# A change to a kernel

A Trainium2 kernel in Tile for eight cores. Each change is traced through the code before it is run; then its result is given, and at the end why.

## The inputs

From the reference program:

~~~python
D_MODEL = 1024
BATCH = 1
SEQ = 2048
DEPTH = 1
DA_HEADS = 4
DA_HEAD_DIM = 64
DA_V_DIM = 2 * DA_HEAD_DIM
DA_WIDTH = DA_HEADS * DA_V_DIM
QK_WIDTH = DA_HEADS * 2 * DA_HEAD_DIM
FT_GROUPS = 4
FT_GROUP_DIM = 128
FT_WIDTH = FT_GROUPS * FT_GROUP_DIM
MIX_WIDTH = DA_WIDTH + FT_WIDTH
IN_PROJ_WIDTH = 2 * QK_WIDTH + DA_WIDTH + FT_WIDTH
D_FF = 2816
CONV_WIDTH = 3
Q_BLOCK = 128
EPS = 1e-6
SUBLN_EPS = 1e-5
kernel_name = "hybrid_diffattn_fnet_convffn_encoder"
_drawn_inputs = setup_float32
def setup_float32(seed: int = 0) -> dict:
    key = jax.random.key(0)
    ks = jax.random.split(key, 16)
    f32 = jnp.float32
    nrm = lambda k, shape, s: (jax.random.normal(k, shape, f32) * s)
    return {
        "x": jax.random.normal(ks[0], (BATCH, SEQ, D_MODEL), f32),
        "g_mix": 1.0 + nrm(ks[1], (DEPTH, D_MODEL), 0.02),
        "w_in": nrm(ks[2], (DEPTH, D_MODEL, IN_PROJ_WIDTH), D_MODEL ** -0.5),
        "lambda_q1": nrm(ks[3], (DEPTH, DA_HEAD_DIM), 0.1),
        "lambda_k1": nrm(ks[4], (DEPTH, DA_HEAD_DIM), 0.1),
        "lambda_q2": nrm(ks[5], (DEPTH, DA_HEAD_DIM), 0.1),
        "lambda_k2": nrm(ks[6], (DEPTH, DA_HEAD_DIM), 0.1),
        "g_subln": 1.0 + nrm(ks[7], (DEPTH, DA_V_DIM), 0.02),
        "w_ft": nrm(ks[8], (DEPTH, FT_GROUPS, FT_GROUP_DIM, FT_GROUP_DIM), FT_GROUP_DIM ** -0.5),
        "w_out": nrm(ks[9], (DEPTH, MIX_WIDTH, D_MODEL), MIX_WIDTH ** -0.5),
        "g_ffn": 1.0 + nrm(ks[10], (DEPTH, D_MODEL), 0.02),
        "w_up": nrm(ks[11], (DEPTH, D_MODEL, 2 * D_FF), D_MODEL ** -0.5),
        "w_conv": nrm(ks[12], (DEPTH, CONV_WIDTH, 2 * D_FF), CONV_WIDTH ** -0.5),
        "b_conv": nrm(ks[13], (DEPTH, 2 * D_FF), 0.01),
        "w_down": nrm(ks[14], (DEPTH, D_FF, D_MODEL), D_FF ** -0.5),
        "g_final": 1.0 + nrm(ks[15], (D_MODEL,), 0.02),
    }
def setup_float32(seed=0):
    import zlib
    import numpy as np
    out = dict(_drawn_inputs(seed))
    spreads = {}
    factors = {'lambda_q1': 4.03,
     'lambda_k1': 2.924,
     'lambda_q2': 8.0,
     'g_subln': 5.391,
     'g_ffn': 4.649,
     'b_conv': 8.0,
     'g_final': 2.864}
    for name, (base, spread) in spreads.items():
        noise = np.random.default_rng([zlib.crc32(name.encode()), seed]).standard_normal(out[name].shape)
        drawn = base * np.exp(spread * noise) if base else spread * noise
        out[name] = __import__('jax').numpy.asarray(drawn.astype(out[name].dtype))
    for name, factor in factors.items():
        out[name] = (out[name] * factor).astype(out[name].dtype)
    return out
def setup_inputs():
    return {k: jnp.asarray(v).astype(jnp.bfloat16) for k, v in setup_float32(0).items()}
~~~

## The kernel

This version passes the check below.

~~~python
from contextlib import ExitStack
import numpy as np
import ml_dtypes
import concourse.bass as bass
from concourse import mybir
from concourse.replica_groups import get_cc_xor_peer_info
BF = mybir.dt.bfloat16
F32 = mybir.dt.float32
ACT = mybir.ActivationFunctionType
ALU = mybir.AluOpType
AX = mybir.AxisListType
S, D, H, DFF = 2048, 1024, 4, 2816
T = S // 8
NP = DFF // 128
CH = [(0, 6), (6, 12), (12, 18), (18, 22)]
DEPTH = 3
SAFE = 36.0
MB = 15 * 128
LAMBDA_INIT = 0.2
def input_shard_spec():
    return {}
def _classes():
    return [(list(range(1, 1025, 2)), 8), (list(range(0, 1025, 4)), 4), (list(range(2, 1025, 4)), 4)]
def _consts():
    bf = ml_dtypes.bfloat16
    c = {}
    c["ident"] = np.eye(128, dtype=np.float32).astype(bf)
    sel = np.zeros((128, 2), np.float32)
    sel[127, 0] = 1.0
    sel[0, 1] = 1.0
    c["sel"] = sel.astype(bf)
    ch = np.arange(128)[:, None].astype(np.float64)
    cs = np.zeros((128, 256))
    cs[:, 0:65] = np.cos(2 * np.pi * ch * np.arange(65)[None] / 128) / 512.0
    cs[:, 193:256] = np.sin(2 * np.pi * ch * np.arange(1, 64)[None] / 128) / 512.0
    c["cs"] = cs.astype(np.float32).astype(bf)
    parts = []
    for ks, nt in _classes():
        n = np.arange(128 * nt, dtype=np.int64)[:, None]
        ang = 2 * np.pi * ((n * np.array(ks, dtype=np.int64)[None]) % S) / S
        t = np.stack([np.cos(ang), np.sin(ang)]).reshape(2, nt, 128, len(ks))
        parts.append(t.transpose(0, 2, 1, 3).reshape(2, 128, -1))
    c["seq"] = np.ascontiguousarray(np.concatenate(parts, axis=2)).astype(np.float32).astype(bf)
    rt = np.zeros((128, 128), np.float32)
    rt[0, 0] = 1.0
    rt[64, 64] = 1.0
    for kk in range(1, 64):
        rt[kk, kk] = 1.0
        rt[128 - kk, kk] = 1.0
        rt[128 - kk, 64 + kk] = 1.0
        rt[kk, 64 + kk] = -1.0
    c["rt"] = rt.astype(bf)
    t = np.arange(S)
    lo, hi = (t % 128).astype(np.float64), (t // 128).astype(np.float64)
    kr = np.zeros((4, S))
    kr[0], kr[1], kr[2], kr[3] = 1.0, 1.0, hi, lo
    c["krows"] = kr.astype(np.float32).astype(bf)
    qr = np.zeros((4, 2, 4, S))
    tp = np.zeros((4, 128, 31 * 128))
    dist = np.abs(np.arange(31 * 128)[None, :] - MB - np.arange(128)[:, None])
    for h in range(4):
        sl = 2.0 ** (-8.0 * (h + 1) / 4) * 8.0
        for s, sg in ((0, 1.0), (1, -1.0)):
            qr[h, s, 0] = -sg * sl * 128 * hi
            qr[h, s, 1] = -sg * sl * lo
            qr[h, s, 2] = sg * sl * 128
            qr[h, s, 3] = sg * sl
        tp[h] = np.exp(-sl / 8.0 * dist)
    c["qrows"] = qr.astype(np.float32).astype(bf)
    c["toep"] = tp.astype(np.float32).astype(bf)
    pc = np.zeros((8, 128, 8), np.float32)
    for r in range(8):
        pc[r, :, 0] = 1.0 if r % 2 == 0 else 0.0
        pc[r, :, 1] = 0.0 if r % 2 == 0 else -1.0
        pc[r, :, 2] = 0.0 if r == 0 else 1.0
        pc[r, :, 3] = 0.0 if r == 7 else 1.0
        pc[r, :, 4] = 1.0 if r % 2 == 0 else -1.0
    c["pc"] = pc
    return c
class InOrder:
    def __init__(self, tc, eng):
        self.tc, self.eng = tc, eng
    def __getattr__(self, name):
        fn = getattr(self.eng, name)
        def call(*a, **k):
            return self.tc.keep_in_program_order(fn(*a, **k))
        return call
def kernel(tc, ins, outs):
    nc = tc.nc
    out = outs[0]
    RG = [list(range(8))]
    C = {k: nc.inline_tensor(v, name="cst_" + k) for k, v in _consts().items()}
    pid = nc.sync.partition_id()
    x = ins["x"]
    sy, ac, ve, gp, pe = nc.sync, nc.scalar, nc.vector, nc.gpsimd, nc.tensor
    LNEXP = "natural_log_exp_and_others"
    SYNC = mybir.DependencyInfo(mybir.DependencyClass.Sync, mybir.DependencyReason.DATA)
    NOSYNC = mybir.DependencyInfo(mybir.DependencyClass.NoSync, mybir.DependencyReason.DATA)
    chain = []
    def behind(b, a):
        tc.add_manual_dep(b.ins, a.ins.name, NOSYNC, reason="queue order")
        return b
    queue = []
    def queued(b):
        if queue:
            behind(b, queue[-1])
        queue.append(b)
        return b
    def bulk(out, in_, after=()):
        b = queued(sy.dma_start(out=out, in_=in_))
        if len(chain) >= DEPTH:
            tc.add_manual_dep(b.ins, chain[-DEPTH].ins.name, SYNC, reason="bulk load pacing")
        for a in after:
            tc.add_manual_dep(b.ins, a.ins.name, SYNC, reason="bulk load behind an exchange")
        chain.append(b)
    ac.preload_act_table_set(LNEXP)
    es0 = ExitStack()
    P0 = es0.enter_context(tc.sbuf_pool(name="pers", bufs=1, side="left"))
    ident = P0.tile([128, 128], BF, name="ident")
    sel = P0.tile([128, 2], BF, name="sel")
    ones = P0.tile([128, 512], BF, name="ones")
    pc = P0.tile([128, 8], F32, name="pc")
    xt = P0.tile([128, 2, D], BF, name="xt")
    xh = P0.tile([128, D], BF, name="xh")
    vT1 = P0.tile([128, 97], F32, name="vT1")
    vT2 = P0.tile([128, 88], F32, name="vT2")
    gsub = P0.tile([128, 1], F32, name="gsub")
    coef = P0.tile([128, 1], F32, name="coef")
    epsb = P0.tile([128, 2], F32, name="epsb")
    gfin = P0.tile([128, D], BF, name="gfin")
    wo = P0.tile([128, 8, D], BF, name="wo")
    zT = P0.tile([128, 4, 258], BF, name="zT")
    h2 = P0.tile([128, 8, 258], BF, name="h2")
    oin = [P0.tile([128, 8, 128], BF, name=f"oin{i}") for i in range(2)]
    ohal = P0.tile([128, 8, 128], BF, name="ohal")
    fin = P0.tile([128, 8, 258], BF, name="fin")
    mixT = P0.tile([128, 4, 258], BF, name="mixT")
    F4 = P0.tile([128, 4, 258], BF, name="F4")
    wft = P0.tile([128, 4, 128], BF, name="wft")
    rt = P0.tile([128, 128], BF, name="rt")
    rw = P0.tile([128, 4, 128], BF, name="rw")
    gfT = vT1[:, 0:8]
    bcv = vT1[:, 9:53]
    w0T = vT1[:, 53:97]
    w1T = vT2[:, 0:44]
    w2T = vT2[:, 44:88]
    esB = ExitStack()
    PB = esB.enter_context(tc.sbuf_pool(name="poolB", bufs=1, side="left"))
    CLS = _classes()
    seq = PB.tile([128, sum(len(ks) * nt for ks, nt in CLS)], BF, name="seq")
    fold = [PB.tile([128, nt, 128], BF, name=f"fold{i}") for i, (_, nt) in enumerate(CLS)]
    v1 = PB.tile([97, 128], BF, name="v1")
    v2 = PB.tile([88, 128], BF, name="v2")
    lamv = PB.tile([128, 4, 64], BF, name="lamv")
    lamp = PB.tile([128, 2, 64], F32, name="lamp")
    lams = PB.tile([128, 4], F32, name="lams")
    fsrc = PB.tile([128, 8, 258], BF, name="fsrc")
    osrc = [PB.tile([128, 9, 128], BF, name=f"osrc{i}") for i in range(2)]
    kq = PB.tile([128, 8, 512], BF, name="kq")
    toep = PB.tile([128, 31 * 128], BF, name="toep")
    vv = PB.tile([128, 8, 2, 130], BF, name="vv")
    ua = PB.tile([128, 8, 2, 128], BF, name="ua")
    esA = ExitStack()
    PA = esA.enter_context(tc.sbuf_pool(name="poolA", bufs=1, side="right"))
    QA = esA.enter_context(tc.psum_pool(name="psA", bufs=1))
    win = PA.tile([128, 8, 2048], BF, name="win")
    cs = PA.tile([128, 256], BF, name="cs")
    gmb = PA.tile([128, D], BF, name="gmb")
    hx = PA.tile([128, 2, D], BF, name="hx")
    junk = PA.tile([128, D], BF, name="junk")
    hT = PA.tile([128, 8, T], BF, name="hT")
    kqs = PA.tile([64, 8, 512], BF, name="kqs")
    vvs = PA.tile([128, 8, 2, 130], BF, name="vvs")
    uas = PA.tile([128, 8, 2, 128], BF, name="uas")
    uT = PA.tile([128, 4, T], BF, name="uT")
    st = PA.tile([128, 8], F32, name="st")
    sqk = PA.tile([64, 8, 512], BF, name="sqk")
    mx = PA.tile([128, 4], F32, name="mx")
    mxb = PA.tile([128, 4], BF, name="mxb")
    fl = PA.tile([1, 4], F32, name="fl")
    fli = PA.tile([1, 1], mybir.dt.int32, name="fli")
    rmx = PA.tile([128, 16], F32, name="rmx")
    kz = PA.tile([128, S], BF, name="kz")
    qp = PA.tile([128, S], BF, name="qp")
    qm = PA.tile([128, S], BF, name="qm")
    sall = PA.tile([128, S], F32, name="sall")
    sone = PA.tile([128, 512], F32, name="sone")
    xv = x[0, bass.ds(pid * T, T), :].rearrange("(t p) d -> p t d", p=128)
    w = ins["w_in"][0].rearrange("(k p) f -> p k f", p=128)
    hid = pid // 2
    for t in range(2):
        sy.dma_start(out=xt[:, t, :], in_=xv[:, t, :])
    ac.dma_start(out=gmb[:], in_=ins["g_mix"][0:1, :].broadcast_to([128, D]))
    ac.dma_start(out=ident[:], in_=C["ident"][:, :])
    for c in range(0, 2048, 256):
        sy.dma_start(out=win[:, :, c:c + 256], in_=w[:, :, c:c + 256])
    qrow = C["qrows"][bass.ds(hid, 1), :, :, :].rearrange("a s f t -> (a s) f t")
    sy.dma_start(out=cs[:], in_=C["cs"][:, :])
    sy.dma_start(out=pc[:], in_=C["pc"][bass.ds(pid, 1), :, :].rearrange("a p f -> (a p) f"))
    ve.memset(ones[:], 1.0)
    ve.memset(epsb[:, 0:1], 1e-6)
    ve.memset(epsb[:, 1:2], 1e-5)
    wm = QA.tile([128, 512], F32, name="wm", tag="mm", bufs=4)
    for i in range(14):
        pe.matmul(wm[:], lhsT=ones[:, 0:128], rhs=ones[:], start=True, stop=True)
    esX = ExitStack()
    cc = esX.enter_context(tc.collective(
        replica_groups=RG, sems=5,
        shared_outs=[kq[0:64], vv[:], ua[:], oin[0][:], oin[1][:], ohal[:], fin[:]]))
    def a2a(sem, dsts, srcs, pats):
        inc = 0
        for d_, s_, p_ in zip(dsts, srcs, pats):
            inc += cc.remote_dma_broadcast_einops(d_, s_, remote_sem=cc.sems[sem], rearrange=p_)
        cc.wait_inc(cc.sems[sem], inc, acquire=dsts)
        return cc.last_trigger
    fixed = [InOrder(tc, e) for e in (ac, ve, gp)]
    fac, fve, fgp = fixed
    sqh = PA.tile([128, 512], BF, name="sqh")
    def hx_scale(t, q):
        hs_ = hx[:, t, q * 512:q * 512 + 512]
        fve.tensor_scalar(out=hs_, in0=hs_, scalar1=st[:, 4 + t:5 + t], scalar2=None, op0=ALU.mult)
    def hx_transpose(t, q):
        pt = QA.tile([128, 4, 128], BF, name="pt", tag="pt", bufs=4)
        for k in range(4):
            pe.transpose(out=pt[:, k, :], in_=hx[:, t, (q * 4 + k) * 128:(q * 4 + k + 1) * 128], identity=ident[:])
        (fac.copy if t == 0 else fve.tensor_copy)(out=hT[:, q * 4:q * 4 + 4, t * 128:(t + 1) * 128], in_=pt[:])
    fac.activation(out=junk[:], in_=xt[:, 0, :], func=ACT.Square, accum_out=st[:, 0:1])
    fac.activation(out=st[:, 2:3], in_=st[:, 0:1], func=ACT.Ln, scale=1.0 / D, bias=epsb[:, 0:1])
    fac.activation(out=st[:, 4:5], in_=st[:, 2:3], func=ACT.Exp, scale=-0.5)
    fac.activation(out=junk[:, 512:D], in_=xt[:, 1, 512:D], func=ACT.Square, accum_out=st[:, 6:7])
    fve.tensor_tensor(out=hx[:, 0, :], in0=xt[:, 0, :], in1=gmb[:], op=ALU.mult)
    fve.scalar_tensor_tensor(out=sqh[:], in0=xt[:, 1, 0:512], scalar=1.0, in1=xt[:, 1, 0:512],
                             op0=ALU.mult, op1=ALU.mult, accum_out=st[:, 1:2])
    fve.tensor_scalar(out=st[:, 7:8], in0=st[:, 1:2], scalar1=1.0 / D, scalar2=1e-6, op0=ALU.mult, op1=ALU.add)
    fgp.tensor_tensor(out=hx[:, 1, 512:D], in0=xt[:, 1, 512:D], in1=gmb[:, 512:D], op=ALU.mult)
    fac.activation(out=st[:, 3:4], in_=st[:, 6:7], func=ACT.Ln, scale=1.0 / D, bias=st[:, 7:8])
    fac.activation(out=st[:, 5:6], in_=st[:, 3:4], func=ACT.Exp, scale=-0.5)
    hx_scale(0, 0)
    hx_scale(0, 1)
    fve.tensor_tensor(out=hx[:, 1, 0:512], in0=xt[:, 1, 0:512], in1=gmb[:, 0:512], op=ALU.mult)
    hx_transpose(0, 0)
    hx_scale(1, 0)
    hx_scale(1, 1)
    hx_transpose(0, 1)
    hx_transpose(1, 0)
    hx_transpose(1, 1)
    gp = fgp
    gp.memset(vvs[:, :, :, 128:130], 1.0)
    gp.memset(osrc[0][:, 8:9, :], 0.0)
    gp.memset(osrc[1][:, 0:1, :], 0.0)
    gp.memset(fsrc[:, 0:1, 0:1], 0.0)
    gp.memset(fsrc[:, 7:8, 257:258], 0.0)
    gp.memset(xh[:], 0.0)
    gp.memset(ohal[:], 0.0)
    for z in (kz, qp, qm):
        gp.memset(z[64:128, :], 0.0)
    gp = nc.gpsimd
    sy.dma_start(out=kz[64:68, :], in_=C["krows"][:, :])
    sy.dma_start(out=qp[64:68, :], in_=qrow[0])
    sy.dma_start(out=qm[64:68, :], in_=qrow[1])
    for ct in range(8):
        ps = QA.tile([128, 256], F32, name="psqk", tag="mm", bufs=4)
        for k in range(8):
            pe.matmul(ps[:], lhsT=win[:, k, ct * 128:(ct + 1) * 128], rhs=hT[:, k, :],
                      start=(k == 0), stop=(k == 7))
        hh, off = ct % 4, (ct // 4) * 256
        cp = ve.tensor_copy if ct % 2 == 0 else ac.copy
        cp(out=kqs[:, 2 * hh, off:off + 256], in_=ps[0:64, :])
        cp(out=kqs[:, 2 * hh + 1, off:off + 256], in_=ps[64:128, :])
    tr1 = a2a(0, [kq[0:64]], [kqs[:]], ["R p S f -> S p R f"])
    vvv = vvs[:].rearrange("p (h c) t f -> p h c t f", c=2)
    uav = uas[:].rearrange("p (h c) t f -> p h c t f", c=2)
    for t in range(2):
        ps = QA.tile([128, 512], F32, name="psv", tag="mm", bufs=4)
        for k in range(8):
            pe.matmul(ps[:], lhsT=hT[:, k, t * 128:(t + 1) * 128], rhs=win[:, k, 1024:1536],
                      start=(k == 0), stop=(k == 7))
        for c_ in range(2):
            b = (ve.tensor_copy if t == 0 else ac.copy)(
                out=vvv[:, :, c_, t, 0:128], in_=ps[:].rearrange("p (h v) -> p h v", h=4))
            if t == 1:
                behind(b, sqa)
        if t == 0:
            sqa = ac.activation(out=sqk[:, 5:8, :], in_=kq[0:64, 5:8, :], func=ACT.Square)
            sqd = behind(ve.tensor_tensor(out=sqk[:, 0:5, :], in0=kq[0:64, 0:5, :], in1=kq[0:64, 0:5, :], op=ALU.mult), b)
    trv = a2a(1, [vv[:]], [vvs[:]], ["R p S t f -> S p R t f"])
    def proj_u(g, prev=None):
        ps = QA.tile([128, 256], F32, name="psu", tag="mm", bufs=4)
        for k in range(8):
            m = pe.matmul(ps[:], lhsT=win[:, k, 1536 + g * 128:1664 + g * 128], rhs=hT[:, k, :],
                          start=(k == 0), stop=(k == 7))
            if k == 0 and prev is not None:
                behind(m, prev)
        if g % 2 == 0:
            behind(ve.tensor_copy(out=uT[:, g, :], in_=ps[:]), sqd)
        else:
            behind(ac.copy(out=uT[:, g, :], in_=ps[:]), sqa)
        return m
    def chan_dft(g):
        for t in range(2):
            pa = QA.tile([128, 256], F32, name="psa", tag="mm", bufs=4)
            pe.matmul(pa[:], lhsT=uT[:, g, t * 128:(t + 1) * 128], rhs=cs[:], start=True, stop=True)
            (ve.tensor_copy if t == 0 else ac.copy)(
                out=uav[:, g, :, t, :], in_=pa[:].rearrange("p (c f) -> p c f", c=2))
    u0 = proj_u(0)
    pn = QA.tile([128, 32], F32, name="pn", tag="pt", bufs=4)
    for r in range(8):
        for c in range(4):
            m = pe.matmul(pn[:, r * 4 + c:r * 4 + c + 1], lhsT=sqk[:, r, c * 128:(c + 1) * 128],
                          rhs=ones[0:64, 0:1], start=True, stop=True, skip_group_check=True)
            if r == 0 and c == 0:
                behind(m, u0)
    with tc.high_priority():
        ve.reduce_max(out=mx[:, 0:2], in_=pn[:].rearrange("p (r q t) -> p q r t", q=2, t=2), axis=AX.XY)
        ve.tensor_scalar(out=mxb[:, 0:2], in0=mx[:, 0:2], scalar1=1.02, scalar2=None, op0=ALU.mult)
    u1 = proj_u(1, prev=m)
    with tc.high_priority():
        pn2 = QA.tile([128, 256], F32, name="pn2", tag="pt", bufs=4)
        for c in range(2):
            m = pe.matmul(pn2[0:1, c * 128:(c + 1) * 128], lhsT=mxb[:, c:c + 1], rhs=ident[:], start=True, stop=True,
                          skip_group_check=True)
            behind(m, u1)
        ve.reduce_max(out=fl[:, 0:2], in_=pn2[0:1, :].rearrange("p (c f) -> p c f", c=2), axis=AX.X)
        ve.tensor_tensor(out=fl[:, 2:3], in0=fl[:, 0:1], in1=fl[:, 1:2], op=ALU.mult)
        ve.tensor_scalar(out=fli[:], in0=fl[:, 2:3], scalar1=float((8.0 * SAFE) ** 2), scalar2=None, op0=ALU.is_le)
    proj_u(2, prev=m)
    chan_dft(0)
    chan_dft(1)
    proj_u(3)
    chan_dft(2)
    chan_dft(3)
    tr2 = a2a(2, [ua[:]], [uas[:]], ["R p S t f -> S p R t f"])
    def later(**kw):
        b = queued(sy.dma_start(**kw))
        tc.add_manual_dep(b.ins, tr1.ins.name, SYNC, reason="load behind an exchange")
    tpv = C["toep"][bass.ds(hid, 1), :, :].rearrange("a p f -> (a p) f")
    for i in range(0, 31, 8):
        a, b = i * 128, min(i + 8, 31) * 128
        later(out=toep[:, a:b], in_=tpv[:, a:b])
    sq_ = C["seq"][bass.ds(pid % 2, 1), :, :].rearrange("a p f -> (a p) f")
    sw = seq.shape[1] // 4
    def load_seq(i, after):
        bulk(seq[:, i * sw:(i + 1) * sw], sq_[:, i * sw:(i + 1) * sw], after=after)
    load_seq(0, [tr1])
    load_seq(1, [tr1])
    for i, nm in enumerate(("lambda_q1", "lambda_k1", "lambda_q2", "lambda_k2")):
        later(out=lamv[:, i, :], in_=ins[nm][0:1, :].broadcast_to([128, 64]))
    load_seq(2, [trv])
    later(out=v1[0:8, :], in_=ins["g_ffn"][0].rearrange("(k p) -> k p", p=128))
    later(out=v1[8:9, :], in_=ins["g_subln"][0:1, :])
    later(out=v1[9:53, :], in_=ins["b_conv"][0].rearrange("(k p) -> k p", p=128))
    later(out=v1[53:97, :], in_=ins["w_conv"][0, 0].rearrange("(k p) -> k p", p=128))
    later(out=v2[0:44, :], in_=ins["w_conv"][0, 1].rearrange("(k p) -> k p", p=128))
    later(out=v2[44:88, :], in_=ins["w_conv"][0, 2].rearrange("(k p) -> k p", p=128))
    later(out=sel[:], in_=C["sel"][:, :])
    later(out=rt[:], in_=C["rt"][:, :])
    later(out=wft[:], in_=ins["w_ft"][0].rearrange("g c d -> c g d"))
    later(out=xh[127:128, :], in_=x[0, bass.ds((pid * T + S - 1) % S, 1), :])
    later(out=xh[0:1, :], in_=x[0, bass.ds((pid * T + T) % S, 1), :])
    load_seq(3, [tr2])
    wov = ins["w_out"][0].rearrange("(k p) f -> p k f", p=128)
    for i in range(4):
        bulk(wo[:, 2 * i:2 * i + 2, :], wov[:, 2 * i:2 * i + 2, :])
    bulk(gfin[:], ins["g_final"][:].unsqueeze(0).broadcast_to([128, D]))
    ve.tensor_copy(out=kq[64:128, :, 0:256], in_=kq[0:64, :, 0:256])
    ve.tensor_copy(out=kq[64:128, :, 384:512], in_=kq[0:64, :, 384:512])
    okv = nc.values_load(fli[0:1, 0:1], min_val=0, max_val=1)
    with tc.If(okv == 0):
        rv = "p (r f) -> p r f"
        ve.tensor_copy(out=kz[0:64, :].rearrange(rv, r=8), in_=kq[0:64, :, 256:512])
        ve.tensor_copy(out=qp[0:64, :].rearrange(rv, r=8), in_=kq[0:64, :, 0:256])
        ve.tensor_copy(out=qm[0:64, :].rearrange(rv, r=8), in_=kq[0:64, :, 0:256])
        pex, ptr, vsl = win[:, 0, :], win[:, 1, :], win[:, 2, :]
        with tc.For_i(0, S, 128) as i0:
            for b in range(4):
                bs = slice(b * 512, b * 512 + 512)
                pm = [QA.tile([128, 512], F32, name="pm", tag="mm", bufs=4) for _ in range(2)]
                for p_, q_ in zip(pm, (qp, qm)):
                    pe.matmul(p_[:], lhsT=q_[:, bass.ds(i0, 128)], rhs=kz[:, bs], start=True, stop=True)
                ve.tensor_copy(out=sone[:], in_=pm[0][:])
                ve.tensor_tensor(out=sall[:, bs], in0=sone[:], in1=pm[1][:], op=ALU.min)
            ve.reduce_max(out=rmx[:, 0:1], in_=sall[:], axis=AX.X)
            ve.tensor_scalar(out=rmx[:, 1:2], in0=rmx[:, 0:1], scalar1=-0.125, scalar2=None, op0=ALU.mult)
            ac.activation(out=pex, in_=sall[:], func=ACT.Exp, scale=0.125, bias=rmx[:, 1:2], accum_out=rmx[:, 2:3])
            ve.reciprocal(out=rmx[:, 3:4], in_=rmx[:, 2:3])
            os_ = QA.tile([128, 128], F32, name="os", tag="pt", bufs=4)
            for g in range(4):
                pt = QA.tile([128, 4, 128], BF, name="ptm", tag="mm", bufs=4)
                for k in range(4):
                    c0 = (g * 4 + k) * 128
                    pe.transpose(out=pt[:, k, :], in_=pex[:, c0:c0 + 128], identity=ident[:])
                ve.tensor_copy(out=ptr[:, g * 512:g * 512 + 512], in_=pt[:].rearrange("p k q -> p (k q)"))
                for k in range(4):
                    kt = g * 4 + k
                    pe.matmul(os_[:], lhsT=ptr[:, kt * 128:kt * 128 + 128], rhs=vv[:, kt // 2, kt % 2, 0:128],
                              start=(kt == 0), stop=(kt == 15))
            ve.tensor_scalar(out=vsl[:, bass.ds(i0, 128)], in0=os_[:], scalar1=rmx[:, 3:4], scalar2=None, op0=ALU.mult)
        ve.tensor_copy(out=vv[:, :, :, 0:128], in_=vsl.rearrange("p (r t f) -> p r t f", r=8, t=2))
        ve.memset(kq[:, :, 0:256], 0.0)
        ve.memset(toep[:], 0.0)
        ve.tensor_copy(out=toep[:, MB:MB + 128], in_=ident[:])
    esA.close()
    esW = ExitStack()
    PW = esW.enter_context(tc.sbuf_pool(name="pwd", bufs=1, side="right", reuse_waits="tile"))
    wd = PW.tile([128, NP, D], BF, name="wd")
    wu0 = PW.tile([128, 8, 2, 768], BF, name="wu0")
    wuv = ins["w_up"][0].rearrange("(k p) f -> p k f", p=128)
    def load_wu(tile, c, after=(), part=range(4)):
        a, b = CH[c]
        for g, kk in [((0, 0), (0, 4), (1, 0), (1, 4))[i] for i in part]:
            bulk(tile[:, kk:kk + 4, g, :], wuv[:, kk:kk + 4, g * DFF + a * 128: g * DFF + b * 128], after=after)
    load_wu(wu0, 0)
    wdv = ins["w_down"][0].rearrange("(k p) f -> p k f", p=128)
    def load_wd(lo, hi, after=()):
        for a in range(lo, hi, 2):
            bulk(wd[:, a:a + 2, :], wdv[:, a:a + 2, :], after=after)
    raw = (pe, ac, ve)
    pe, ac, ve = (InOrder(tc, e) for e in raw)
    esP = ExitStack()
    PP = esP.enter_context(tc.sbuf_pool(name="poolP", bufs=1, side="right", reuse_waits="tile"))
    QB = esP.enter_context(tc.psum_pool(name="psB", bufs=1, reuse_waits="tile"))
    rden = PP.tile([128, 2, 9], F32, name="rden")
    rdc = PP.tile([128, 2, 9], F32, name="rdc")
    def slot(name):
        return QB.tile([128, 2, 512], F32, name=name, tag="pss", bufs=3)
    def scores(i):
        hf, b, R = i // 16, (i // 8) % 2, i % 8
        ps = slot("pss")
        for u, t in ((0, 1), (1, 0)):
            rows = slice(64 * t, 64 * t + 64)
            pe.matmul(ps[:, u, :].rearrange("p (j q) -> p j q", j=4), lhsT=kq[rows, R, 256 + t * 128:384 + t * 128],
                      rhs=kq[rows, 4 * b:4 * b + 4, hf * 128:hf * 128 + 128], start=True, stop=True)
        pt = PP.tile([128, 1024], BF, name="ptl", tag="ptl", bufs=7)
        ac.activation(out=pt[:].rearrange("p (j u q) -> p u j q", j=4, u=2), in_=ps[:].rearrange("p u (j q) -> p u j q", j=4),
                      func=ACT.Exp, scale=0.125)
        return pt
    def decay(i, pt):
        hf, b, R = i // 16, (i // 8) % 2, i % 8
        m0 = (14 - 2 * R + 8 * b + hf) * 128
        ve.tensor_tensor(out=pt[:], in0=pt[:], in1=toep[:, m0:m0 + 1024], op=ALU.mult)
    def av(i, pt):
        b, R = (i // 8) % 2, i % 8
        for jj in range(4):
            for u in range(2):
                pe.matmul(acc[jj // 2][:, (jj % 2) * 132:(jj % 2) * 132 + 129],
                          lhsT=pt[:, (2 * jj + u) * 128:(2 * jj + u) * 128 + 128], rhs=vv[:, R, 1 - u, 0:129],
                          start=(R == 0 and u == 0 and jj % 2 == 0), stop=(R == 7 and u == 1), skip_group_check=True)
    def lam_block(part):
        if part == 0:
            ve.tensor_tensor(out=lamp[:], in0=lamv[:, 0::2, :], in1=lamv[:, 1::2, :], op=ALU.mult)
            ve.reduce_sum(out=lams[:, 0:2], in_=lamp[:], axis=AX.X)
        elif part == 1:
            ac.activation(out=lams[:, 2:4], in_=lams[:, 0:2], func=ACT.Exp)
        else:
            ve.scalar_tensor_tensor(out=lams[:, 0:1], in0=lams[:, 2:3], scalar=LAMBDA_INIT, in1=lams[:, 3:4],
                                    op0=ALU.add, op1=ALU.subtract)
            ve.scalar_tensor_tensor(out=coef[:], in0=lams[:, 0:1], scalar=pc[:, 1:2], in1=pc[:, 0:1],
                                    op0=ALU.mult, op1=ALU.add)
    def folds():
        a, b = ua[:].rearrange("p r t f -> p (r t) f")[:, 0:8, :], ua[:].rearrange("p r t f -> p (r t) f")[:, 8:16, :]
        tmp = PP.tile([128, 8, 128], BF, name="tmp", tag="ftmp", bufs=1)
        ve.tensor_tensor(out=fold[0][:], in0=a, in1=b, op=ALU.subtract)
        gp.tensor_tensor(out=tmp[:], in0=a, in1=b, op=ALU.add)
        gp.tensor_tensor(out=fold[1][:], in0=tmp[:, 0:4, :], in1=tmp[:, 4:8, :], op=ALU.add)
        gp.tensor_tensor(out=fold[2][:], in0=tmp[:, 0:4, :], in1=tmp[:, 4:8, :], op=ALU.subtract)
    base = [sum(len(ks) * nt for ks, nt in CLS[:ci]) for ci in range(len(CLS))]
    def dft(ci):
        ks, nt = CLS[ci]
        L, st_ = len(ks), ks[1] - ks[0]
        pf = slot("pf")[:, 0, 0:L]
        for n in range(nt):
            pe.matmul(pf, lhsT=fold[ci][:, n, :], rhs=seq[:, base[ci] + n * L:base[ci] + (n + 1) * L],
                      start=(n == 0), stop=(n == nt - 1))
        c0 = (2, 1, 3)[ci]
        lo, hi = fsrc[:, 0:4, c0:258:st_], fsrc[:, 4:8, c0:258:st_]
        if ci == 1:
            lo, hi = fsrc[:, 0:4, 1:257:4], fsrc[:, 4:8, 1:257:4]
        ve.tensor_copy(out=lo, in_=pf[:, 0:128 * nt // 2].rearrange("p (r m) -> p r m", r=4))
        if ci == 1:
            ve.tensor_scalar(out=hi, in0=pf[:, 1:257][:, ::-1].rearrange("p (r m) -> p r m", r=4), scalar1=pc[:, 4:5],
                             scalar2=None, op0=ALU.mult)
        else:
            gp.tensor_scalar(out=hi, in0=lo[:, ::-1, ::-1], scalar1=pc[:, 4:5], scalar2=None, op0=ALU.mult)
        if ci == 2:
            gp.tensor_copy(out=fsrc[:, 1:8, 0:1], in_=fsrc[:, 0:7, 256:257])
            gp.tensor_copy(out=fsrc[:, 0:7, 257:258], in_=fsrc[:, 1:8, 1:2])
    def preps():
        pr = slot("pr")
        pe.matmul(pr[:, 0, :], lhsT=rt[:], rhs=wft[:].rearrange("p g d -> p (g d)"), start=True, stop=True)
        pe.matmul(pr[:, 1, 0:97], lhsT=v1[:], rhs=ident[0:97, 0:97], start=True, stop=True, skip_group_check=True)
        pe.matmul(pr[:, 1, 97:185], lhsT=v2[:], rhs=ident[0:88, 0:88], start=True, stop=True, skip_group_check=True)
        ve.tensor_copy(out=rw[:].rearrange("p g d -> p (g d)"), in_=pr[:, 0, :])
        ve.tensor_copy(out=vT1[:], in_=pr[:, 1, 0:97])
        ve.tensor_copy(out=vT2[:], in_=pr[:, 1, 97:185])
        ve.tensor_scalar(out=gsub[:], in0=vT1[:, 8:9], scalar1=1.0 - LAMBDA_INIT, scalar2=None, op0=ALU.mult)
    def z_prep(g):
        pz = slot("pz")
        for i in range(2):
            pe.matmul(pz[:, i, 0:258], lhsT=rw[:, g + i, :], rhs=F4[:, g + i, :], start=True, stop=True)
        ve.tensor_copy(out=zT[:, g:g + 2, :], in_=pz[:, :, 0:258])
    def sub_sum(i, dve_only):
        osum = P0.tile([128, 4, 128], BF, name="osum", tag="osum", bufs=2)
        osq = P0.tile([128, 4, 128], BF, name="osq", tag="osq", bufs=1)
        ors = P0.tile([128, 12], F32, name="ors", tag="ors", bufs=2)
        ve.tensor_tensor(out=osum[:], in0=oin[i][:, 0::2, :], in1=oin[i][:, 1::2, :], op=ALU.add)
        for h in (0, 2, 1, 3):
            if h < 2 or dve_only:
                ve.scalar_tensor_tensor(out=osq[:, h, :], in0=osum[:, h, :], scalar=1.0, in1=osum[:, h, :],
                                        op0=ALU.mult, op1=ALU.mult, accum_out=ors[:, h:h + 1])
            else:
                ac.activation(out=osq[:, h, :], in_=osum[:, h, :], func=ACT.Square, accum_out=ors[:, h:h + 1])
        return osum, ors
    def sub_ln(osum, ors):
        ac.activation(out=ors[:, 4:8], in_=ors[:, 0:4], func=ACT.Ln, scale=1.0 / 128, bias=epsb[:, 1:2])
    def sub_exp(osum, ors):
        ac.activation(out=ors[:, 8:12], in_=ors[:, 4:8], func=ACT.Exp, scale=-0.5)
    def sub_scale(osum, ors, dve_only):
        for h in (0, 2, 1, 3):
            if h < 2 or dve_only:
                pin(ve.tensor_scalar(out=osum[:, h, :], in0=osum[:, h, :], scalar1=ors[:, 8 + h:9 + h], scalar2=None, op0=ALU.mult))
            else:
                pin(ac.mul(osum[:, h, :], osum[:, h, :], ors[:, 8 + h:9 + h]))
    def sub_transpose(i, osum, pt):
        for h in range(4):
            pin(pe.transpose(out=pt[:, h, :], in_=osum[:, h, :], identity=ident[:]))
        pin(ve.tensor_scalar(out=mixT[:, :, 1 + i * 128:129 + i * 128], in0=pt, scalar1=gsub[:], scalar2=None, op0=ALU.mult))
    def pin(b):
        return b
    trig = []
    def evac(qr):
        hf, j0 = qr // 2, 4 * (qr % 2)
        av_ = [acc[b][:, 0:264].rearrange("p (j f) -> p j f", f=132) for b in range(2)]
        rd = [rden[:, hf, j0 + 2 * b:j0 + 2 * b + 2] for b in range(2)]
        for b in range(2):
            ve.reciprocal(out=rd[b].unsqueeze(2), in_=av_[b][:, :, 128:129])
        if qr == 3:
            rc = rdc[:, hf, 0:2]
            ve.tensor_scalar(out=rc, in0=rd[0], scalar1=coef[:], scalar2=None, op0=ALU.mult)
            for j in range(2):
                ac.mul(osrc[hf][:, hf + j0 + j, :], av_[0][:, j, 0:128], rc[:, j:j + 1])
        for b in range(2) if qr < 3 else (1,):
            jb = hf + j0 + 2 * b
            ve.scalar_tensor_tensor(out=osrc[hf][:, jb:jb + 2, :], in0=av_[b][:, :, 0:128], scalar=coef[:],
                                    in1=rd[b].unsqueeze(2).broadcast_to([128, 2, 128]), op0=ALU.mult, op1=ALU.mult)
    def send(hf):
        hp = 0 if hf == 0 else 127
        hs = osrc[0][0:1, 1:9, :] if hf == 0 else osrc[1][127:128, 0:8, :]
        dsts, srcs = [oin[hf][:], ohal[hp:hp + 1]], [osrc[hf][:, hf:hf + 8, :], hs]
        if hf == 0:
            dsts.append(fin[:])
            srcs.append(fsrc[:])
        trig.append(a2a(3 + hf, dsts, srcs, ["R p S f -> S p R f"] * 3))
    pts = {i: scores(i) for i in range(2)}
    acc = [QB.tile([128, 512], F32, name=f"acc{b}") for b in range(2)]
    def extras(m):
        if m == 0:
            folds()
            lam_block(0)
        elif m < 3:
            lam_block(m)
        elif 4 <= m < 7:
            dft(m - 4)
        elif m == 9:
            preps()
        elif m == 11:
            gp.tensor_tensor(out=F4[:], in0=fin[:, 0::2, :], in1=fin[:, 1::2, :], op=ALU.add)
            nrm.extend(sub_sum(0, True))
        elif m == 12:
            sub_ln(*nrm)
        elif m == 13:
            sub_exp(*nrm)
            sub_scale(*nrm, True)
        elif m == 14:
            sub_transpose(0, nrm[0], QB.tile([128, 16, 128], BF, name="ptc", tag="pss", bufs=3)[:, 0:4, :])
        elif m == 15:
            z_prep(0)
            z_prep(2)
    nrm = []
    for m in range(17):
        for i in (2 * m + 2, 2 * m + 3):
            if i < 32:
                pts[i] = scores(i)
        if m == 0:
            for _ in range(4):
                pe.matmul(acc[1][:], lhsT=ones[:, 0:128], rhs=ones[:], start=True, stop=True)
        else:
            av(2 * m - 2, pts.pop(2 * m - 2))
            av(2 * m - 1, pts.pop(2 * m - 1))
        if m < 16:
            decay(2 * m, pts[2 * m])
        if m % 4 == 0 and m > 0:
            evac(m // 4 - 1)
            if m % 8 == 0:
                send(m // 8 - 1)
        if m < 16:
            decay(2 * m + 1, pts[2 * m + 1])
        extras(m)
        if m == 8:
            load_wd(0, 12, after=[trig[0]])
    load_wd(12, NP, after=[trig[1]])
    esX.close()
    esP.close()
    esB.close()
    esC = ExitStack()
    PC = esC.enter_context(tc.sbuf_pool(name="poolC", bufs=1, side="left", reuse_waits="tile"))
    wu = [wu0]
    wu1 = PC.tile([128, 8, 2, 768], BF, name="wu1")
    xT = PC.tile([128, 8, 258], BF, name="xT")
    xg = PC.tile([128, 8, 258], BF, name="xg")
    act_t = PC.tile([128, NP, 256], BF, name="act_t")
    wu2 = PC.tile([128, 8, 2, 768], BF, name="wu2")
    rsb = PC.tile([128, 258], BF, name="rsb")
    lnb = PC.tile([128, 258], F32, name="lnb")
    load_wu(wu1, 1, after=[trig[1]])
    load_wu(wu2, 2, after=[trig[1]])
    wu += [wu1, wu2]
    esQ = ExitStack()
    QC = esQ.enter_context(tc.psum_pool(name="psC", bufs=1, reuse_waits="tile"))
    sqt = P0.tile([128, 8, 258], BF, name="sqt", tag="fin")
    pos = {}
    BANKS = {0: 0, 1: 1, 2: 2, 3: 3, 4: 4, 5: 6, 6: 7}
    first = {b: QC.tile([128, 512], F32, name=f"po_b{b}", tag=f"b{b}", bufs=1) if b != 5 else
             QC.tile([128, 4, 128], BF, name="ptc", tag="b5", bufs=1) for b in range(8)}
    def bank(dt):
        pos[dt] = first[BANKS[dt]] if dt < 7 else QC.tile([128, 512], F32, name="po7", tag="b0", bufs=1)
        return pos[dt][:, 0:258]
    def out_a(dt):
        ds = slice(dt * 128, dt * 128 + 128)
        po = bank(dt)
        for g in range(4):
            pin(pe.matmul(po, lhsT=wo[:, 4 + g, ds], rhs=zT[:, g, :], start=(g == 0), stop=False, skip_group_check=True))
        for t in range(2):
            pin(pe.matmul(po[:, 1 + t * 128:129 + t * 128], lhsT=xt[:, t, ds], rhs=ident[:], start=False, stop=False, skip_group_check=True))
        pin(pe.matmul(po[:, 0::257], lhsT=xh[:, ds], rhs=sel[:], start=False, stop=False, skip_group_check=True))
    def out_b(dt):
        ds = slice(dt * 128, dt * 128 + 128)
        po = pos[dt][:, 0:258]
        for h in range(4):
            pin(pe.matmul(po, lhsT=wo[:, h, ds], rhs=mixT[:, h, :], start=False, stop=(h == 3), skip_group_check=True))
        ac.activation(out=sqt[:, dt, :], in_=po, func=ACT.Square)
        ve.tensor_copy(out=xT[:, dt, :], in_=po)
        ve.tensor_scalar(out=xg[:, dt, :], in0=xT[:, dt, :], scalar1=gfT[:, dt:dt + 1], scalar2=None, op0=ALU.mult)
    for dt in range(5):
        out_a(dt)
    osum, ors = sub_sum(1, False)
    sub_ln(osum, ors)
    sub_exp(osum, ors)
    out_a(5)
    hal = pos[5][:, 264:280].rearrange("p (a b) -> p a b", a=2)
    hs = P0.tile([128, 4, 8], F32, name="hs")
    hqb = P0.tile([128, 8], BF, name="hqb")
    for h in range(4):
        for c in range(2):
            pin(pe.matmul(hal[:, 0, 2 * h:2 * h + 2], lhsT=ohal[:, 2 * h + c, :], rhs=sel[:], start=False,
                          stop=(c == 1), skip_group_check=True))
    pin(ve.tensor_copy(out=hs[:, 0, :], in_=hal[:, 0, :]))
    pin(ve.tensor_tensor(out=hqb[:], in0=hs[:, 0, :], in1=hs[:, 0, :], op=ALU.mult))
    sub_scale(osum, ors, False)
    out_a(6)
    pin(pe.matmul(hal[:, 1, :], lhsT=ones[:, 0:128], rhs=hqb[:], start=False, stop=True, skip_group_check=True))
    pin(ac.activation(out=hs[:, 1, :], in_=hal[:, 1, :], func=ACT.Ln, scale=1.0 / 128, bias=epsb[:, 1:2]))
    pin(ac.activation(out=hs[:, 2, :], in_=hs[:, 1, :], func=ACT.Exp, scale=-0.5))
    sub_transpose(1, osum, first[5][:])
    pin(ve.scalar_tensor_tensor(out=mixT[:, :, 0::257], in0=hs[:, 0, :].rearrange("p (h s) -> p h s", h=4), scalar=gsub[:],
                                in1=hs[:, 2, :].rearrange("p (h s) -> p h s", h=4), op0=ALU.mult, op1=ALU.mult))
    pst = QC.tile([128, 258], F32, name="pst", tag="b5", bufs=1)
    for dt in range(8):
        out_b(dt)
        if dt == 2:
            out_a(7)
        if dt > 0:
            pin(pe.matmul(pst[:], lhsT=ones[:, 0:128], rhs=sqt[:, dt - 1, :], start=(dt == 1), stop=False))
    pin(pe.matmul(pst[:], lhsT=ones[:, 0:128], rhs=sqt[:, 7, :], start=False, stop=True))
    ac.activation(out=lnb[:], in_=pst[:], func=ACT.Ln, scale=1.0 / D, bias=epsb[:, 0:1])
    ac.activation(out=rsb[:], in_=lnb[:], func=ACT.Exp, scale=-0.5)
    ve.tensor_scalar(out=xg[:, :, 0:1], in0=xg[:, :, 0:1], scalar1=pc[:, 2:3], scalar2=None, op0=ALU.mult)
    ve.tensor_scalar(out=xg[:, :, 257:258], in0=xg[:, :, 257:258], scalar1=pc[:, 3:4], scalar2=None, op0=ALU.mult)
    for k in range(8):
        ve.tensor_tensor(out=h2[:, k, :], in0=xg[:, k, :], in1=rsb[:], op=ALU.mult)
    esQ.close()
    pe, ac, ve = raw
    esR = ExitStack()
    QD = esR.enter_context(tc.psum_pool(name="psD", bufs=1, reuse_waits="tile"))
    wu3 = PW.tile([128, 8, 2, 512], BF, name="wu3", tag="wu0")
    load_wu(wu3, 3)
    wu.append(wu3)
    YC = [[(0, 512), (512, 1024)], [(0, 512), (512, 768), (768, 1024)]]
    y = [[QD.tile([128, 512], F32, name=f"y{t}{c}") for c in range(2)] for t in range(2)]
    def resid(t, c):
        a, b = YC[t][c]
        for dt in range(a // 128, b // 128):
            m = pe.matmul(y[t][c][:, dt * 128 - a:dt * 128 - a + 128], lhsT=xT[:, dt, 1 + t * 128:129 + t * 128],
                          rhs=ident[:], start=(dt == a // 128), stop=False, skip_group_check=True)
        return m
    for t in range(2):
        for c in range(2):
            resid(t, c)
    def down(t, i, cs_=(0, 1)):
        for c in cs_:
            a, b = YC[t][c]
            pe.matmul(y[t][c][:, 0:b - a], lhsT=act_t[:, i, t * 128:(t + 1) * 128], rhs=wd[:, i, a:b],
                      start=False, stop=(i == NP - 1), skip_group_check=True)
    for i in range(NP):
        c = next(q for q in range(4) if CH[q][0] <= i < CH[q][1])
        t3s = []
        for g in range(2):
            pu = QD.tile([128, 258], F32, name="pu", tag="pu", bufs=4)
            cl = (i - CH[c][0]) * 128
            for k in range(8):
                pe.matmul(pu[:], lhsT=wu[c][:, k, g, cl:cl + 128], rhs=h2[:, k, :], start=(k == 0), stop=(k == 7))
            f = g * NP + i
            t1 = PC.tile([128, 256], F32, name="t1", tag="t1", bufs=3)
            t2 = PC.tile([128, 256], F32, name="t2", tag="t2", bufs=2)
            t3 = PC.tile([128, 256], BF, name="t3", tag="t3", bufs=4)
            ac.activation(out=t1[:], in_=pu[:, 1:257], func=ACT.Identity, scale=w1T[:, f:f + 1], bias=bcv[:, f:f + 1])
            ve.scalar_tensor_tensor(out=t2[:], in0=pu[:, 0:256], scalar=w0T[:, f:f + 1], in1=t1[:], op0=ALU.mult, op1=ALU.add)
            ve.scalar_tensor_tensor(out=t3[:], in0=pu[:, 2:258], scalar=w2T[:, f:f + 1], in1=t2[:], op0=ALU.mult, op1=ALU.add)
            t3s.append(t3)
        sg = PC.tile([128, 256], BF, name="sg", tag="sg", bufs=2)
        ac.activation(out=sg[:], in_=t3s[0][:], func=ACT.Silu)
        ve.tensor_tensor(out=act_t[:, i, :], in0=sg[:], in1=t3s[1][:], op=ALU.mult)
        if i > 1:
            down(0, i - 2)
    tc.keep_in_program_order(ac.preload_act_table_set(LNEXP))
    down(0, NP - 2)
    down(0, NP - 1)
    ov = out[0].rearrange("(r t p) f -> t p r f", t=2, p=128)
    gat = [(P0 if t == 0 else PC).tile([128, 7, D], BF, name=f"gat{t}", tag=("wo", "wu1")[t]) for t in range(2)]
    for g in gat:
        gp.memset(g[:], 0.0)
    with tc.collective(replica_groups=RG, shared_outs=[g[:] for g in gat], sems=5) as cc:
        NEAR = (1, 2, 3)
        FAR = (4, 5, 6, 7)
        for t in range(2):
            plan = [(NEAR, 0, D, cc.sems[0]), (FAR, 0, D, cc.sems[1])] if t == 0 else [
                (NEAR, 0, D, cc.sems[2]), (FAR, 0, D // 2, cc.sems[3]), (FAR, D // 2, D, cc.sems[4])]
            ys = PC.tile([128, 6], F32, name="ys", tag="ys", bufs=2)
            yg = PC.tile([128, D], BF, name="yg", tag="yg", bufs=2)
            yj = PC.tile([128, 512], BF, name="yj", tag="yj", bufs=2)
            yo = P0.tile([128, D], BF, name=f"yo{t}", tag=f"oin{t}")
            if t == 1:
                y[1].append(QD.tile([128, 256], F32, name="y12", tag="pu", bufs=4))
                resid(1, 2)
            n = len(YC[t])
            for c, (a, b) in enumerate(YC[t]):
                if t == 1:
                    for i in range(NP):
                        down(1, i, (c,))
                yc = y[t][c][:, 0:b - a]
                ac.activation(out=yj[:, 0:b - a], in_=yc, func=ACT.Square, accum_out=ys[:, c:c + 1])
                ve.tensor_tensor(out=yg[:, a:b], in0=yc, in1=gfin[:, a:b], op=ALU.mult)
                if c == 0:
                    ve.tensor_scalar(out=ys[:, 3:4], in0=ys[:, 0:1], scalar1=1.0 / D, scalar2=1e-6, op0=ALU.mult, op1=ALU.add)
                elif c < n - 1:
                    ve.scalar_tensor_tensor(out=ys[:, 3:4], in0=ys[:, c:c + 1], scalar=1.0 / D, in1=ys[:, 3:4],
                                            op0=ALU.mult, op1=ALU.add)
            ac.activation(out=ys[:, 4:5], in_=ys[:, n - 1:n], func=ACT.Ln, scale=1.0 / D, bias=ys[:, 3:4])
            ac.activation(out=ys[:, 5:6], in_=ys[:, 4:5], func=ACT.Exp, scale=-0.5)
            ve.tensor_scalar(out=yo[:], in0=yg[:], scalar1=ys[:, 5:6], scalar2=None, op0=ALU.mult)
            for arm in tc.SwitchCoreId([mybir.EngineType.Pool], n=128):
                rank = arm.logical % 8
                if rank == 0:
                    cc.wait_entry_barrier(synchronizes=[])
                for ranks, a, b, sem in plan:
                    if rank in ranks:
                        to = get_cc_xor_peer_info(arm.logical, rank)
                        cc.remote_dma(gat[t][:, rank - 1, a:b], yo[:, a:b], remote_sem=sem, pid=to.peer_pid,
                                      routing_id=to.peer_routing_id, dma_engine_mask=to.peer_dma_mask)
                    elif rank == 0:
                        total = sum(bin(get_cc_xor_peer_info(arm.logical + r, r).peer_dma_mask).count("1") for r in ranks)
                        cc.wait_inc(sem, total, acquire=[gat[t][:, ranks[0] - 1:ranks[-1], a:b]])
            with tc.If(pid == 0):
                sy.dma_start(out=ov[t][:, 0, :], in_=yo[:])
                for ranks, a, b, sem in plan:
                    sy.dma_start(out=ov[t][:, ranks[0]:ranks[-1] + 1, a:b], in_=gat[t][:, ranks[0] - 1:ranks[-1], a:b])
    esR.close()
    esC.close()
    esW.close()
    es0.close()
~~~

## The check

Each version is built for the chip and then run in the instruction-level simulator with its race detector on. The run must end, and the outputs must be finite and agree with the reference within bounds. A version can fail by a data race, a semaphore race, a deadlock, NaN or inf, wrong values, a read of memory that it has not written, or a refusal by the build. The simulator fills memory that was never written with NaN and refuses most reads of bytes that still belong to an earlier tile. Tile gives a tile its slot at its first write; tiles of one tag take their slots in the order in which the code first writes them, while other ready work may be reordered; a deadlock over slots is found when the kernel is built.

## Change 1, to the kernel above

~~~diff
--- before.py
+++ after.py
@@ -160,19 +160,19 @@
     toep = PB.tile([128, 31 * 128], BF, name="toep")
     vv = PB.tile([128, 8, 2, 130], BF, name="vv")
     ua = PB.tile([128, 8, 2, 128], BF, name="ua")
+    cs = PB.tile([128, 256], BF, name="cs")
+    uas = PB.tile([128, 8, 2, 128], BF, name="uas")
+    uT = PB.tile([128, 4, T], BF, name="uT")
     esA = ExitStack()
     PA = esA.enter_context(tc.sbuf_pool(name="poolA", bufs=1, side="right"))
     QA = esA.enter_context(tc.psum_pool(name="psA", bufs=1))
     win = PA.tile([128, 8, 2048], BF, name="win")
-    cs = PA.tile([128, 256], BF, name="cs")
     gmb = PA.tile([128, D], BF, name="gmb")
     hx = PA.tile([128, 2, D], BF, name="hx")
     junk = PA.tile([128, D], BF, name="junk")
     hT = PA.tile([128, 8, T], BF, name="hT")
     kqs = PA.tile([64, 8, 512], BF, name="kqs")
     vvs = PA.tile([128, 8, 2, 130], BF, name="vvs")
-    uas = PA.tile([128, 8, 2, 128], BF, name="uas")
-    uT = PA.tile([128, 4, T], BF, name="uT")
     st = PA.tile([128, 8], F32, name="st")
     sqk = PA.tile([64, 8, 512], BF, name="sqk")
     mx = PA.tile([128, 4], F32, name="mx")
@@ -327,9 +327,6 @@
     chan_dft(0)
     chan_dft(1)
     proj_u(3)
-    chan_dft(2)
-    chan_dft(3)
-    tr2 = a2a(2, [ua[:]], [uas[:]], ["R p S t f -> S p R t f"])
     def later(**kw):
         b = queued(sy.dma_start(**kw))
         tc.add_manual_dep(b.ins, tr1.ins.name, SYNC, reason="load behind an exchange")
@@ -357,11 +354,7 @@
     later(out=wft[:], in_=ins["w_ft"][0].rearrange("g c d -> c g d"))
     later(out=xh[127:128, :], in_=x[0, bass.ds((pid * T + S - 1) % S, 1), :])
     later(out=xh[0:1, :], in_=x[0, bass.ds((pid * T + T) % S, 1), :])
-    load_seq(3, [tr2])
-    wov = ins["w_out"][0].rearrange("(k p) f -> p k f", p=128)
-    for i in range(4):
-        bulk(wo[:, 2 * i:2 * i + 2, :], wov[:, 2 * i:2 * i + 2, :])
-    bulk(gfin[:], ins["g_final"][:].unsqueeze(0).broadcast_to([128, D]))
+    load_seq(3, [trv])
     ve.tensor_copy(out=kq[64:128, :, 0:256], in_=kq[0:64, :, 0:256])
     ve.tensor_copy(out=kq[64:128, :, 384:512], in_=kq[0:64, :, 384:512])
     okv = nc.values_load(fli[0:1, 0:1], min_val=0, max_val=1)
@@ -409,7 +402,6 @@
         a, b = CH[c]
         for g, kk in [((0, 0), (0, 4), (1, 0), (1, 4))[i] for i in part]:
             bulk(tile[:, kk:kk + 4, g, :], wuv[:, kk:kk + 4, g * DFF + a * 128: g * DFF + b * 128], after=after)
-    load_wu(wu0, 0)
     wdv = ins["w_down"][0].rearrange("(k p) f -> p k f", p=128)
     def load_wd(lo, hi, after=()):
         for a in range(lo, hi, 2):
@@ -551,14 +543,26 @@
             srcs.append(fsrc[:])
         trig.append(a2a(3 + hf, dsts, srcs, ["R p S f -> S p R f"] * 3))
     pts = {i: scores(i) for i in range(2)}
+    pcd = slot("pcd")
+    for g in range(2):
+        for t in range(2):
+            pe.matmul(pcd[:, g, t * 256:t * 256 + 256], lhsT=uT[:, 2 + g, t * 128:(t + 1) * 128], rhs=cs[:],
+                      start=True, stop=True, skip_group_check=True)
+        for t in range(2):
+            ve.tensor_copy(out=uav[:, 2 + g, :, t, :], in_=pcd[:, g, t * 256:t * 256 + 256].rearrange("p (c f) -> p c f", c=2))
+    tr2 = a2a(2, [ua[:]], [uas[:]], ["R p S t f -> S p R t f"])
+    wov = ins["w_out"][0].rearrange("(k p) f -> p k f", p=128)
+    for i in range(4):
+        bulk(wo[:, 2 * i:2 * i + 2, :], wov[:, 2 * i:2 * i + 2, :])
+    bulk(gfin[:], ins["g_final"][:].unsqueeze(0).broadcast_to([128, D]))
+    load_wu(wu0, 0)
     acc = [QB.tile([128, 512], F32, name=f"acc{b}") for b in range(2)]
     def extras(m):
-        if m == 0:
+        if m == 2:
             folds()
-            lam_block(0)
-        elif m < 3:
-            lam_block(m)
-        elif 4 <= m < 7:
+        if 1 <= m < 4:
+            lam_block(m - 1)
+        if 4 <= m < 7:
             dft(m - 4)
         elif m == 9:
             preps()
~~~

### Trace

1. The diff in order.
 - `cs`, `uas` and `uT` move from poolA (right) to poolB (left).
 - `chan_dft(2)`, `chan_dft(3)` and `tr2 = a2a(2, ...)` leave phase A.
 - `load_seq(3, ...)` takes `trv` in place of `tr2`; the `wo` and `gfin` loads leave that place.
 - `load_wu(wu0, 0)` leaves its place after `PW` opens.
 - After `pts = {...}` comes `pcd = slot("pcd")` (tag `pss`, 3 slots of 2 banks), eight-operand work on `uT`, `cs` and `uav`, then `a2a(2)` on `cc.sems[2]`, the `wo`/`gfin` loads and `load_wu(wu0, 0)`.
 - `folds()` moves from m=0 to m=2, and `lam_block(0..2)` from m=0..2 to m=1..3.

2. Space. The moved tiles are `cs` 512 B, `uas` 8·2·128·2 = 4096 B and `uT` 4·256·2 = 2048 B, 6656 B in all. In phase A the sum of left and right is unchanged. In phase P the three now coexist with `wd`, `wu0` and `ptl`.
 - Pers: `wo` 16384, `xt` 4096, `h2` and `fin` 4128 each, `oin` 4096, `xh`, `gfin` and `ohal` 2048 each, fifteen of 2080 or smaller, and the `osum`, `osq`, `ors`, `hs`, `hqb` tags: about 53.1 KB.
 - PoolB: `seq` (512·8 + 257·4 + 256·4)·2 = 12296, `fold` 4096, `fsrc` 4128, `osrc` 4608, `kq` 8192, `toep` 7936, `vv` 4160, `ua` 4096, small ones about 1.6 KB: about 51.1 KB, now 57.8 KB.
 - PW: 45056 + 24576 = 69632. PP: 7·2048 + 2048 + 192 = 16576.
 - Total near 197,060 B against about 212,992 B usable. More than 15 KB remains. Phase C holds neither poolB nor poolA, so its sum does not move.

3. Are the moved names written before they are read? `cs` is loaded by `sy.dma_start(out=cs[:], ...)`. `uT[:, 2]` is written by `proj_u(2)` on Vector and `uT[:, 3]` by `proj_u(3)` on Scalar; both calls stay. `uav` is built from `uas[:]` after the tile exists, and poolB stays open until `esB.close()`, so `esA.close()` no longer ends them. `chan_dft(0)` and `chan_dft(1)` still fill h=0,1 of `uas`. The new loop fills h=2+g, that is 2 and 3, for t=0 and 1. All 16 blocks (R=2h+c, t) are covered before the send.

4. Shapes and legality of the new matmuls. `lhsT=uT[:, 2+g, t*128:(t+1)*128]` is [128,128], `rhs=cs[:]` is [128,256], and the output is fp32 columns 0:256 or 256:512 of one bank. Each stays inside one 2 KiB bank. The copy input `"p (c f) -> p c f"` gives [128,2,128], the same as `uav[:, 2+g, :, t, :]`. Vector reads PSUM and writes bf16 to SBUF, which is legal. Values equal those of `chan_dft`.

5. Does the second `start=True` in a bank spoil the first result? For g=0, the t=0 matmul writes columns 0:256, then t=1 clears the bank's bits and writes 256:512. The Trainium skill's PSUM page says a first matmul clears the bits over the bank and leaves the data. Neither region is accumulated into later, so both survive until the copies. No loss follows.

6. Bank collision. Bank g gets both matmuls before its copies; g=1 lies in the other bank of the slot. The dependency of each copy on its matmul is on one tile, `pcd`, and the tracker of Tile serializes same-bank pairs of two engines. PE starts g=1 while Vector reads g=0: different banks.

7. Slots of `pss`. First writes are `scores(0)`, `scores(1)`, `pcd` (three slots), then at m=0 `scores(2)` and `scores(3)`, which need two of the three slots back; those of 0 and 1 are freed by their `Exp`. At m=1 `scores(4)` may take the `pcd` slot, freed by the four Vector copies. Are those copies behind something waiting on `scores(4)`? They are issued in program order on Vector before `decay(0)` and wait only for `pcd` matmuls, which wait for QA banks and `uT`. No cycle. With `acc`, 6 + 2 = 8 banks. At m=4, `dft(0)` takes a slot between `scores(11)` and `scores(12)`; every holder is read by an already issued instruction.

8. PSUM under `pcd` belonged to QA. `QB` has `reuse_waits="tile"`, so the first write waits for the former tiles' readers, all issued before.

9. The exchange. `a2a(2)` still sends `uas` to `ua` once, with `cc.sems[2]` used nowhere else in this collective; sems 0, 1, 3 and 4 keep one use each there. Its position is after `tc.If(okv == 0)`. Does the If body touch `ua`, `uas`, `uT` or `cs`? It writes `kz`, `qp`, `qm`, `sone`, `sall`, `rmx`, `win`, `vv`, `kq` and `toep` only. Every core runs `a2a(2)` whichever arm it took, so no peer lacks an increment. The sends need only Vector work that precedes any wait on `ua`, so the cores cannot wait in a ring.

10. `folds()` at m=2. It reads `ua`, acquired by `cc.wait_inc(..., acquire=dsts)` in `a2a(2)`, traced earlier. Vector may stall at `fold[0]`, yet the arrival depends on peers' `pcd` copies, which precede their m=2. `fold[0]` is first read by `dft(0)` at m=4, `fold[1]` at m=5 and `fold[2]` at m=6. `tmp` is allocated once. GpSimd reads SBUF only.

11. Branch structure of `extras`. m=0: nothing. m=1: `lam_block(0)`. m=2: `folds()`, `lam_block(1)`. m=3: `lam_block(2)` writes `coef`. m=4: `evac(0)` runs, reading `coef`, one trip after its write. m=4..6 then reach `dft`, and the chain 9, 11..15 hangs on the second `if`, so none is skipped. `fsrc` is complete at m=6, before `send(0)` at m=8.

12. The sync queue. `load_seq(3, [trv])` writes a fresh quarter of `seq`; nothing was there before, so losing `tr2` opens no hazard. It is read by `dft` through the tile dependency. `wo` is first read in `out_a`, `gfin` at the end, `wu0` in the last loop: all after their writes in program order. `xh`, `wft` and the others keep their places ahead. `queued` adds `behind(b, queue[-1])` in trace order, so no backward edge arises: seq3, `wo`, `gfin`, `wu0`, then at m=8 `wd`. The pacing edge to `chain[-3]` always points back.

13. `wu0` lies over dead poolA bytes, and PW has `reuse_waits="tile"`. Its loads wait for releases of phase A tiles, none of which depends on anything behind `wu0` on sync. Does `ptl` compete with it? It is in `PP`, another region. `wu3` with tag `wu0` is first written later.

14. The end of `uas`. PoolC reuses poolB's bytes after `esX.close()` and `esB.close()`, with tile waits. `osrc`, sent the same way, already sits in poolB; for `uas` the send is far earlier, and the `wu1` and `wu2` loads also carry `after=[trig[1]]`. How the library records the local read of a send is not printed; the dependency falls to the tile's release.

15. Weighing. No fault was found. The riskiest new access is the Vector copy of `pcd` into `uas` followed by the send now traced among the scores. It is closed by `uav` naming the same tile that `a2a(2, [ua[:]], [uas[:]], ...)` reads, and for the reader by `acquire=dsts`. What remains uncertain is builder behaviour around the exchange issued after the If. The forecast is that the version should pass.

Verdict before the run: it passes the check (chance of passing: 88 in 100).

### Result

The version passed the check.

## Why change 1 passed

A near version read memory that it had not written, or went out of bounds:

~~~text
concourse.bass_interp.WorkerFailure: Worker process crashed during simulation: 1 (exit code 1), 4 (exit code 1), 5 (exit code 1), 8 (exit code 1)
Worker 1 raised RuntimeError: Attempt to read data for sbuf tensor coef_109 (id: 15) accessed memory that's uninitialized
(The other workers' errors are in this exception's `raised`, and on stderr.)
~~~

From that version to this one:

~~~diff
--- before.py
+++ after.py
@@ -561,7 +561,6 @@
         if m == 2:
             folds()
-            lam_block(0)
-        elif m in (3, 4):
-            lam_block(m - 2)
+        if 1 <= m < 4:
+            lam_block(m - 1)
         if 4 <= m < 7:
             dft(m - 4)
~~~

The easiest place to break was the order of `coef`. Its only write is the last line of `lam_block(2)`, and its first reader is `evac(0)`, in `scalar=coef[:]`. The loop calls `evac(m // 4 - 1)` at m=4 before `extras(m)` of the same trip.

In the passing version `if 1 <= m < 4: lam_block(m - 1)` runs parts 0, 1 and 2 at m=1, 2 and 3. `coef` is therefore written one trip before `evac(0)`, and both are Vector instructions issued through `InOrder`.

The near version had `lam_block(0)` at m=2 and `elif m in (3, 4): lam_block(m - 2)`, so part 2 fell in `extras(4)`, behind `evac(0)`. The message says `sbuf tensor coef_109` "accessed memory that's uninitialized". It does not name the instruction; the reader is likely the `scalar_tensor_tensor` of `evac(0)`. The rule comes from the code and the message: a dependency follows program order, so a read traced before the only write has no write to wait for.

The moved DFT work holds too. `pcd` takes the third `pss` slot, its four Vector copies fill h=2 and 3 of `uas` before `a2a(2)`, and `folds()` reads `ua`, which is in `acquire=dsts`, so that read waits for the exchange's count.

On a chip. No chip run of this version is shown, and a pass in the simulator leaves that open.

The trace in hindsight. The forecast was right. Step 11 decided it: it puts the write of `coef` at m=3 and the read at m=4.

False in step 9: "The sends need only Vector work". `chan_dft(0)` and `chan_dft(1)` also fill `uas` by `ac.copy` at t=1, and the new `pcd` matmuls read `uT[:, 3]`, which `ac.copy` wrote. No ring follows, since that Scalar work also precedes any read of `ua`.

False in step 9: the If body writes the listed tiles "only". It also writes the PSUM tiles `pm`, `ptm` and `os`; none is among the four asked about.

False in step 11: the chain 9, 11..15 "hangs on the second `if`". The new `extras` has three: `if m == 2`, `if 1 <= m < 4` and `if 4 <= m < 7`, and the chain hangs on the third. The conclusion that none is skipped stands.

Loose in step 1: the "eight-operand work" is eight instructions, four matmuls and four copies.

Steps 14 and 15 left the local read of a send and the exchange traced after the If to unseen builder behaviour. The pass settles both for the simulator's run.

To carry over. When one-time work is shifted to later trips of a pipelined loop, find the first trip that reads its result and check whether that read stands before or after the shifted call within the trip.
